# A change to a kernel

A Trainium2 kernel in Tile. Each change is traced through the code before it is run; then its result is given, and at the end why.

## The inputs

From the reference program:

~~~python
D_MODEL = 1024
BATCH = 1
SEQ = 256
DEPTH = 1
N_MIXERS = 2
D_RNN = 1280
LRU_BLOCKS = 16
LRU_BLOCK_W = D_RNN // LRU_BLOCKS
CONV_W = 4
LRU_C = 8.0
N_HEADS = 16
N_KV_HEADS = 4
HEAD_DIM = 64
GROUP = N_HEADS // N_KV_HEADS
WINDOW = 128
ATT_BLOCK = WINDOW
Q_DIM = N_HEADS * HEAD_DIM
KV_DIM = N_KV_HEADS * HEAD_DIM
QKV_DIM = Q_DIM + 2 * KV_DIM
N_GROUPS = 4
EXPERTS_PER_GROUP = 8
N_EXPERTS = N_GROUPS * EXPERTS_PER_GROUP
TOP_K = 2
D_EXPERT = 512
MOE_BLOCK = 128
ALPHA = (2 * DEPTH) ** 0.25
BETA = (8 * DEPTH) ** -0.25
LN_EPS = 1e-5
N_REC_LAYERS = (DEPTH + N_MIXERS - 1) // N_MIXERS
N_ATT_LAYERS = DEPTH // N_MIXERS
DEPTH_2 = 2
ALPHA_2 = (2 * DEPTH_2) ** 0.25
BETA_2 = (8 * DEPTH_2) ** -0.25
N_A = (DEPTH_2 + 1) // 2
N_B = DEPTH_2 // 2
D_FF = 2816
ML_HEADS = 4
ML_DQK = D_MODEL // (2 * ML_HEADS)
ML_DV = D_MODEL // ML_HEADS
ML_QK = ML_HEADS * ML_DQK
ML_PROJ = 2 * ML_QK + 2 * D_MODEL + 4 * ML_HEADS
CHUNK = 64
N_Q_HEADS = D_MODEL // HEAD_DIM
BLOCK = 128
def setup_inputs(seed=0):
    out = dict(first_inputs(seed))
    for name, value in second_inputs(seed + 1).items():
        if name != "x":
            out[name + "_2"] = value
    return out
def setup_inputs(seed=0):
    import zlib
    import numpy as np
    out = dict(_drawn_inputs(seed))
    spreads = {}
    factors = {'rec_conv_b': 2.821,
     'rec_b_r': 34.006,
     'rec_b_i': 26.102,
     'moe_b_group': 4.853,
     'moe_b_expert': 4.93,
     'ml_norm_g_2': 26.488,
     'at_sink_2': 31.648}
    for name, (base, spread) in spreads.items():
        noise = np.random.default_rng([zlib.crc32(name.encode()), seed]).standard_normal(out[name].shape)
        drawn = base * np.exp(spread * noise) if base else spread * noise
        out[name] = __import__('jax').numpy.asarray(drawn.astype(out[name].dtype))
    for name, factor in factors.items():
        out[name] = (out[name] * factor).astype(out[name].dtype)
    return out
~~~

## The kernel

This version passes the check below. Parts that the changes do not touch are left out, as marked.

~~~python
import math
from contextlib import ExitStack
import numpy as np
import concourse.bass as bass
import concourse.tile as tile
from concourse import mybir
F32 = mybir.dt.float32
F16 = mybir.dt.float16
I32 = mybir.dt.int32
AF = mybir.ActivationFunctionType
OP = mybir.AluOpType
AX = mybir.AxisListType.X
P = 128
S = 256
D = 1024
KD = D // P
NT = S // P
# ... lines 18 to 22 left out
D_EXP = 512
# ... lines 24 to 29 left out
EPS = 1e-5
ALPHA1 = 2.0 ** 0.25
ALPHA2 = 4.0 ** 0.25
WIN = 128
BIG = 1e30
SW = 256.0
SX = 16.0
SH = 4.0
SY = 4.0
CE = 2048
GATE_PAIRS = [[kt for kt in range(CT)
               if any((kt * P) // BW <= n <= (kt * P + P - 1) // BW
                      for n in range((m * P) // BW, (m * P + P - 1) // BW + 1))]
              for m in range(CT)]
N_PAIRS = sum(len(x) for x in GATE_PAIRS)
GATE_M_PER_CHUNK = 5
GATE_COLS = max(sum(len(x) for x in GATE_PAIRS[m:m + GATE_M_PER_CHUNK])
                for m in range(0, CT, GATE_M_PER_CHUNK)) * P
class Stream:
    def __init__(self, nc, spool, hpool, ns, nh):
        self.nc, self.spool, self.hpool = nc, spool, hpool
        self.cap = {"s": ns, "h": nh}
        self.live = {"s": [], "h": []}
        self.chunks = []
        self.stage = {}
        self.pair = {}
        self.dma_at = 0
# ... lines 57 to 62 stand in the diff
    def _slot(self, pool, c, dtype):
        live = self.live[pool]
        while live and live[0][1]:
            live.pop(0)
        if len(live) >= self.cap[pool]:
            return None
        live.append([c, False])
        if pool == "s":
            return self.spool.tile([P, CE], F32, tag="w", name=f"ws{c}")
        if dtype == F32:
            return self.hpool.tile([P, CE], F32, tag="wp", name=f"wm{c}")
        return self.hpool.tile([P, 2, CE], F16, tag="wp", name=f"wp{c}")
    def _free(self, pool, c):
        for e in self.live[pool]:
            if e[0] == c:
                e[1] = True
    def loads(self):
        while self.dma_at < len(self.chunks):
            c = self.dma_at
# ... lines 82 to 93 stand in the diff
            return False
        ap, cols, kind, pool = self.chunks[c]
        if kind == "raw":
            self.prep_at += 1
            return True
        if c not in self.stage:
            self.loads()
            if c not in self.stage:
                return False
        t = self._slot("h", c, F16)
        if t is None:
            return False
        w = self.stage.pop(c)
        scale = kind
        h = cols // 2
        for a, b in ((0, h), (h, cols)):
            self.nc.scalar.activation(t[:, 0, a:b], w[:, a:b], AF.Copy, scale=scale)
            self.nc.vector.scalar_tensor_tensor(t[:, 1, a:b], w[:, a:b], scale, t[:, 0, a:b],
                                                op0=OP.mult, op1=OP.subtract)
        self.pair[c] = t
        self._free(pool, c)
        self.prep_at += 1
        return True
    def pump(self, n=1):
        self.loads()
        if not self.hold:
            for _ in range(n):
                if self.prep_at >= self.limit or not self.prep_one():
                    break
        self.loads()
    def get(self, c):
        while self.prep_at <= c:
            if not self.prep_one():
                raise RuntimeError(f"chunk {c} cannot be had")
        self.loads()
        if self.chunks[c][2] == "raw":
            return self.stage[c]
        return self.pair[c]
# ... lines 132 to 138 stand in the diff
class Build:
    def __init__(self, tc, ins, out, ns=7, nh=7, stages=None):
        self.tc, self.nc, self.i, self.out = tc, tc.nc, ins, out
        self.ns, self.nh = ns, nh
        self.stages = stages
    def mm3(self, ps, w, x, first, last, swap=False):
        mm = self.nc.tensor.matmul
        wh, wl = w
        xh, xl = x
        a = ((wh, xh), (wl, xh), (wh, xl))
        for n, (l, r) in enumerate(a):
            mm(ps, l, r, start=first and n == 0, stop=last and n == 2)
    def run(self):
        with ExitStack() as ctx:
            tc, nc = self.tc, self.nc
            ctx.enter_context(tc.manual_schedule())
            self.cp = ctx.enter_context(tc.tile_pool(name="cp", bufs=1))
            self.act = ctx.enter_context(tc.tile_pool(name="act", bufs=1))
            sp = ctx.enter_context(tc.tile_pool(name="sp", bufs=self.ns))
            hp = ctx.enter_context(tc.tile_pool(name="hp", bufs=self.nh))
            self.pj = ctx.enter_context(tc.tile_pool(name="pj", bufs=4, space=bass.MemoryType.PSUM))
            self.po = ctx.enter_context(tc.tile_pool(name="po", bufs=1, space=bass.MemoryType.PSUM))
            self.st = Stream(nc, sp, hp, self.ns, self.nh)
            self.plan()
            self.consts()
            self.body()
    def bank(self, name):
        return self.pj.tile([P, 512], F32, tag="pj", name=name)
    def plan(self):
        st, i = self.st, self.i
        self.c = {}
        def seq(key, ap, kind):
            self.c[key] = [st.add(ap[n], ap.shape[-1], kind) for n in range(ap.shape[0])]
        self.c["x"] = [st.add(i["xt"], CE, "raw")]
        w = i["rec_in"]
        seq("rec_in_r", w[0:CT // 2], SW)
        self.c["gates"] = [st.add(i["rec_gate"][n], GATE_COLS, "raw") for n in range(i["rec_gate"].shape[0])]
        seq("rec_in_g", w[CT // 2:], SW)
        seq("rec_out", i["rec_out"], SW)
# ... lines 178 to 187 stand in the diff
            seq(("ffn_in", f), i["ffn_in"][f], SW)
            seq(("ffn_out", f), i["ffn_out"][f], SW)
            if f == 0:
                seq("ml_g", i["ml_g"], SW)
                seq("ml_qk", i["ml_qk"], SW)
                seq("ml_vo", i["ml_vo"], SW)
                seq("ml_out", i["ml_out"], SW)
            if f == 2:
                seq("at_qkv", i["at_qkv"], SW)
                seq("at_out", i["at_out"], SW)
    def const_tile(self, shape, dtype, name):
        return self.cp.tile(shape, dtype, name=name)
    def consts(self):
        nc, i = self.nc, self.i
        self.st.loads()
        jp = self.const_tile([P, P], I32, "jp")
        nc.gpsimd.iota(jp, pattern=[[1, P]], base=0, channel_multiplier=-1)
        self.ident = self.const_tile([P, P], F32, "ident")
        nc.vector.tensor_scalar(self.ident, jp, 0.0, None, op0=OP.is_equal)
        self.jp = jp
        self.rp = self.const_tile([P, 9, CT], F32, "rp")
        nc.scalar.dma_start(self.rp, i["rec_par"])
        self.lnc = self.const_tile([P, 2, 8, KD], F32, "lnc")
        nc.scalar.dma_start(self.lnc, i["ln_col"])
        self.lns = self.const_tile([P, 2, 8, KD], F32, "lns")
        nc.vector.tensor_scalar(self.lns, self.lnc, SX, None, op0=OP.mult)
        self.mhalf = self.const_tile([P, 1], F32, "mhalf")
        nc.gpsimd.memset(self.mhalf, -0.5)
        self.gb = self.const_tile([64, 2], F32, "gb")
        nc.scalar.dma_start(self.gb, i["ml_gb"])
# ... lines 218 to 225 stand in the diff
        self.lnr = t
    def rstd(self, out, var, eps):
        nc = self.nc
        nc.gpsimd.tensor_scalar_add(out, var, eps)
# ... lines 230 to 236 stand in the diff
        return r, mv
    def ln_stats(self, n, tt, r, make):
        nc = self.nc
        stt = self.act.tile([P, 2, 6], F32, tag="bst", bufs=2, name=f"bst{n}_{tt}")
        mv = self.act.tile([P, 3], F32, tag="mv", bufs=2, name=f"mv{n}_{tt}")
        for m in make:
            m()
        for h in range(2):
            nc.vector.bn_stats(stt[:, h], r[:, h * 512:(h + 1) * 512])
        nc.vector.bn_aggr(mv[:, 0:2], stt)
        return mv
    def ln_z(self, z, r, mv, eps):
        self.rstd(mv[:, 2:3], mv[:, 1:2], eps)
        for h in range(2):
            s = slice(h * 512, (h + 1) * 512)
            self.nc.vector.tensor_scalar(z[:, s], r[:, s], mv[:, 0:1], mv[:, 2:3], op0=OP.subtract, op1=OP.mult)
        return z
    def ln_t(self, n, tt, z, split=True):
        nc = self.nc
        tab = self.lns if split else self.lnc
        xs = self.act.tile([P, KD, P], F32, tag="xs", bufs=2, name=f"xs{n}_{tt}")
        t0 = tt * P
        ps = [self.po.tile([P, 512], F32, tag=f"po{tt}{h}", name=f"lt{n}_{tt}{h}") for h in range(2)]
        for h in range(2):
            for k in range(4):
                kk = 4 * h + k
                nc.tensor.transpose(ps[h][:, k * P:(k + 1) * P], z[:, kk * P:(kk + 1) * P], self.ident)
        for h in range(2):
            for k in range(4):
                kk = 4 * h + k
                src, g, b = ps[h][:, k * P:(k + 1) * P], tab[:, 0, n, kk:kk + 1], tab[:, 1, n, kk:kk + 1]
                if k == 3:
                    nc.scalar.activation(xs[:, kk, :], src, AF.Identity, scale=g, bias=b)
                else:
                    nc.vector.tensor_scalar(xs[:, kk, :], src, g, b, op0=OP.mult, op1=OP.add)
            if split:
                ks = slice(4 * h, 4 * h + 4)
                nc.scalar.activation(self.xh[:, ks, t0:t0 + P], xs[:, ks, :], AF.Copy)
        if split:
            for h in range(2):
                ks = slice(4 * h, 4 * h + 4)
                nc.vector.tensor_tensor(self.xl[:, ks, t0:t0 + P], xs[:, ks, :], self.xh[:, ks, t0:t0 + P],
                                        op=OP.subtract)
        return xs
    def ln_x(self, tt, z):
        nc = self.nc
        nc.gpsimd.tensor_tensor(self.xa[:, tt], z, self.lnr[:, 0], op=OP.mult)
        nc.gpsimd.tensor_tensor(self.xa[:, tt], self.xa[:, tt], self.lnr[:, 1], op=OP.add)
    def ln_final(self, tt, r, mv, eps):
# ... lines 286 to 288 left out
        for s in sl:
            nc.vector.scalar_tensor_tensor(r[:, s], r[:, s], mv[:, 0:1], self.lnr[:, 0, s], op0=OP.subtract, op1=OP.mult)
        for n, s in enumerate(sl):
            nc.vector.scalar_tensor_tensor(r[:, s], r[:, s], mv[:, 2:3], self.lnr[:, 1, s], op0=OP.mult, op1=OP.add)
            (nc.sync, nc.scalar)[n].dma_start(self.out[tt * P:(tt + 1) * P, s], r[:, s])
    def x3(self, k, ts=slice(0, S)):
        return self.xh[:, k, ts], self.xl[:, k, ts]
    def wpair(self, t, a, b):
        return t[:, 0, a:b], t[:, 1, a:b]
    def out_proj(self, n, key, yh, yl, nk, scale, alpha, fill, split=True, final=False, order=None, hooks={}):
        nc, st = self.nc, self.st
        ids = self.c[key]
        lead = min(6, nk - 1)
        po = [[self.po.tile([P, 512], F32, tag=f"po{t}{h}", name=f"po{n}_{t}{h}") for h in range(2)] for t in range(2)]
        used = {}
        def step(t, k):
            c = ids[k // 2]
            w = st.get(c)
            o = (k % 2) * D
# ... lines 308 to 310 left out
            used[c] = used.get(c, 0) + 1
# ... lines 312 to 345 left out
        st.hold = False
# ... lines 347 to 352 left out
    def rglru(self):
        nc, st, i = self.nc, self.st, self.i
        with ExitStack() as ctx:
            wk = ctx.enter_context(self.tc.tile_pool(name="rg", bufs=2))
            xc = wk.tile([P, CT, S], F32, bufs=1, name="xc")
            aa = wk.tile([P, CT, S], F32, bufs=1, name="aa")
            vv = wk.tile([P, CT, S], F32, bufs=1, name="vv")
            mm_ = wk.tile([P, CT, S], F32, bufs=1, name="mm_")
            self.ln_rows(0)
            self.router_consts()
            cw, cb, br, bi, lam = 0, 4, 5, 6, 7
            xw = st.get(self.c["x"][0]).rearrange("p (k s) -> p k s", k=KD)
            for h in range(2):
                s = slice(4 * h, 4 * h + 4)
                nc.scalar.activation(self.xh[:, s], xw[:, s], AF.Copy, scale=SX)
                nc.vector.scalar_tensor_tensor(self.xl[:, s], xw[:, s], SX, self.xh[:, s], op0=OP.mult,
# ... lines 369 to 371 left out
            def proj(key, m, pump=True):
                c = self.c[key][m // 2]
                w = st.get(c)
                p = self.bank(f"pr{key}{m}")
                for k in range(KD):
                    a = ((m % 2) * KD + k) * P
                    self.mm3(p[:, :S], self.wpair(w, a, a + P), xp(k), k == 0, k == KD - 1)
# ... lines 379 to 383 left out
            st.get(self.c["rec_in_r"][0])
            rp = self.rp
            g = wk.tile([P, 6, CT], F32, bufs=1, name="rgp")
# ... lines 387 to 394 left out
            xrp = [wk.tile([P, S + 4], F32, bufs=1, name=f"xrp{n}") for n in range(3)]
# ... lines 396 to 399 left out
            def gate(m):
                c = self.c["gates"][m // GATE_M_PER_CHUNK]
                w = st.get(c)
                n0 = sum(len(GATE_PAIRS[q]) for q in range(m - m % GATE_M_PER_CHUNK, m))
                p = self.bank(f"pg{m}")
                for gi in range(2):
                    cc = self.c["gates"][gi * 2 + m // GATE_M_PER_CHUNK]
                    w = st.get(cc)
# ... lines 408 to 445 left out
            yb = {}
            def mix(m):
                nc.vector.tensor_tensor(vv[:, m], vv[:, m], mm_[:, m], op=OP.mult)
                nc.vector.tensor_tensor_scan(vv[:, m], aa[:, m], vv[:, m], 0.0, op0=OP.mult, op1=OP.add)
                yb[m] = wk.tile([P, S], F32, name=f"yy{m}", tag="ti")
                nc.vector.scalar_tensor_tensor(yb[m], vv[:, m], 0.5 * SY, gl[m], op0=OP.mult, op1=OP.mult)
                nc.scalar.activation(yh[:, m], yb[m], AF.Copy)
            def low(m):
                nc.vector.tensor_tensor(yl[:, m], yb[m], yh[:, m], op=OP.subtract)
# ... lines 455 to 457 left out
            yy = mm_.bitcast(F16)
# ... lines 459 to 469 left out
            self.xs = {}
            def fill(tt, part, xs):
                self.xs[tt] = xs
                if part == 1:
                    return
                for k in range(KD):
                    nc.tensor.matmul(self.logits[:, tt * 36:tt * 36 + 36], xs[:, k], self.wr[:, k], start=k == 0,
                                     stop=k == KD - 1)
            self.wr = self.act.tile([P, KD, 36], F32, name="wr")
            nc.scalar.dma_start(self.wr, i["moe_r"])
            self.out_proj(0, "rec_out", yh, yl, CT, SY * SW, ALPHA1, fill, split=False)
    def softplus(self, pool, z, shape, name):
        nc = self.nc
        t = [pool.tile(shape, F32, bufs=1, name=f"{name}{n}") for n in range(4)]
# ... lines 484 to 488 left out
        V = nc.vector
        V.scalar_tensor_tensor(t[0], z, -1.0, z, op0=OP.mult, op1=OP.max)
        nc.scalar.activation(t[0], t[0], AF.Exp, scale=-1.0)
        V.tensor_scalar(t[1], t[0], 2.0, None, op0=OP.add)
        V.reciprocal(t[1], t[1])
        V.tensor_tensor(t[0], t[0], t[1], op=OP.mult)
        V.tensor_tensor(t[1], t[0], t[0], op=OP.mult)
# ... lines 496 to 498 left out
        V.scalar_tensor_tensor(t[2], t[2], 2.0, t[0], op0=OP.add, op1=OP.mult)
    def router_consts(self):
        nc = self.nc
        V = nc.vector
        T = lambda shape, name: self.cp.tile(shape, F32, name=name)
# ... lines 504 to 508 left out
        V.tensor_scalar(self.j32, self.jf, float(CAP), None, op0=OP.mult)
# ... lines 510 to 512 left out
        V.tensor_scalar(self.tri, self.jp, 0.0, None, op0=OP.is_gt)
# ... lines 514 to 517 left out
    def router(self, wk):
        nc = self.nc
        T = lambda shape, name: wk.tile(shape, F32, bufs=1, name=name)
        V = nc.vector
# ... lines 522 to 552 left out
        V.tensor_tensor(ge, G, gm.to_broadcast([P, NT, 4]), op=OP.subtract)
# ... lines 554 to 562 left out
        V.scalar_tensor_tensor(sl, ov, 1e6, sl, op0=OP.mult, op1=OP.add)
        slot = T([P, NT, 2], "slot")
# ... lines 565 to 567 left out
                V.scalar_tensor_tensor(tmp[:, 2 * n + t], M[:, n, t], 1.0, sl[:, t], op0=OP.mult, op1=OP.mult,
                                       accum_out=slot[:, t, n:n + 1])
        def gates():
            gg = T([P, NT, 1], "gg")
            V.tensor_reduce(gg, ge, axis=AX, op=OP.add)
            V.reciprocal(gg, gg)
            V.tensor_scalar(gt[:, :, 0:1], gt[:, :, 1:2], 1.0, None, op0=OP.add)
            V.reciprocal(gt[:, :, 0:1], gt[:, :, 0:1])
            V.tensor_tensor(gt[:, :, 0:1], gt[:, :, 0:1], gg, op=OP.mult)
            V.tensor_tensor(gt[:, :, 1:2], gt[:, :, 1:2], gt[:, :, 0:1], op=OP.mult)
        def spill():
            gov, gov2, cnt = T([P, NT, 32], "gov"), T([P, NT, 32], "gov2"), T([P, 1], "cnt")
            for n, d in enumerate((gov, gov2)):
                V.tensor_tensor(d, M[:, n], ov, op=OP.mult)
            V.tensor_tensor(ov, gov, gov2, op=OP.add)
            V.tensor_reduce(cnt, ov, axis=mybir.AxisListType.XY, op=OP.add)
            for n, d in enumerate((gov, gov2)):
                V.tensor_tensor(d, d, gt[:, :, n:n + 1].to_broadcast([P, NT, 32]), op=OP.mult)
            V.tensor_tensor(gov, gov, gov2, op=OP.add)
            pf = self.bank("flag")
            nc.tensor.matmul(pf[:, 0:1], ones, cnt, start=True, stop=True)
            flag = wk.tile([P, 1], I32, bufs=1, name="flag")
            V.tensor_copy(flag, pf[:, 0:1])
            return gov, flag
        return slot, gt, gates, spill
    def moe(self, fill):
        nc, st, i = self.nc, self.st, self.i
# ... lines 595 to 608 stand in the diff
                og = wk.tile([P, NT, P], F32, name=f"og{q}", tag="og")
                t2 = wk.tile([P, NT, P], F32, name=f"ot{q}", tag="ot")
                for t in range(NT):
                    V.tensor_scalar(og[:, t], jq, sq[:, q, t, 0:1], None, op0=OP.is_equal)
                    V.tensor_scalar(t2[:, t], jq, sq[:, q, t, 1:2], None, op0=OP.is_equal)
                V.tensor_tensor(oh, og, t2, op=OP.add)
                xg = wk.tile([P, KD, P], F32, name=f"xg{q}", tag="xg")
                for h in range(2):
                    p = self.bank(f"xg{q}_{h}")
                    for k in range(4):
                        kk = 4 * h + k
                        for t in range(NT):
                            nc.tensor.matmul(p[:, k * P:(k + 1) * P], self.xa[:, t, kk * P:(kk + 1) * P], oh[:, t],
                                             start=t == 0, stop=t == NT - 1)
                    V.tensor_copy(xg[:, 4 * h:4 * h + 4], p.rearrange("p (k s) -> p k s", k=4))
                if q == 0:
                    gates()
                for t in range(NT):
                    V.tensor_scalar(og[:, t], og[:, t], gt[:, t, 0:1], None, op0=OP.mult)
                    V.scalar_tensor_tensor(og[:, t], t2[:, t], gt[:, t, 1:2], og[:, t], op0=OP.mult, op1=OP.add)
                p = self.bank(f"st{q}")
                for t in range(NT):
                    nc.tensor.transpose(p[:, t * P:(t + 1) * P], og[:, t], self.ident)
                sT = wk.tile([P, S], F32, name=f"sT{q}", tag="sT")
                nc.scalar.activation(sT, p[:, :S], AF.Copy)
                return xg, sT
            def quad_in(q, xg):
                hp = {}
                for m in ("w1", "w3"):
                    hp[m] = self.bank(f"h{m}{q}")
                for h in range(2):
                    for m in ("w1", "w3"):
                        ws = [st.get(self.c["moe"][q, m, h, e]) for e in range(4)]
                        for k in range(4):
                            for e in range(4):
                                r = slice(e * CAP, (e + 1) * CAP)
                                nc.tensor.matmul(hp[m][r, :], xg[:, 4 * h + k, r], ws[e][:, k * 512:(k + 1) * 512],
                                                 start=h == 0 and k == 0, stop=h == 1 and k == 3)
# ... lines 647 to 653 stand in the diff
            def quad_t(q, hd):
# ... lines 655 to 661 stand in the diff
                yp = [self.po.tile([P, 512], F32, tag=f"po0{n}", name=f"yp{q}_{n}") for n in range(2)]
                for h in range(2):
                    ws = [st.get(self.c["moe"][q, "w2", h, e]) for e in range(4)]
                    for k in range(2):
                        for n in range(2):
                            for e in range(4):
                                r = slice(e * CAP, (e + 1) * CAP)
                                nc.tensor.matmul(yp[n][r, :], hT[:, 2 * h + k, r],
                                                 ws[e][:, k * D + n * 512:k * D + n * 512 + 512],
                                                 start=h == 0 and k == 0, stop=h == 1 and k == 1)
# ... lines 672 to 678 stand in the diff
            def combine(q, y, sT):
                last = q == nq - 1
                for t in range(NT):
                    for n in range(2):
                        c = self.po.tile([P, 512], F32, tag=f"po1{n}", name=f"cb{q}_{t}{n}")
                        s = slice(n * 512, (n + 1) * 512)
                        nc.tensor.matmul(c, sT[:, t * P:(t + 1) * P], y[:, s], start=True, stop=True)
                        V.tensor_tensor(acc[:, t, s], acc[:, t, s], c, op=OP.add)
            nxt = select(0)
            prev = None
# ... lines 689 to 698 stand in the diff
                    combine(*prev)
                hT = quad_t(q, hd)
# ... lines 701 to 708 stand in the diff
            st.prep_one()
            self.ln_t(1, 0, zs[0])
            self.ln_x(0, zs[0])
            st.prep_one()
            fill(0, 0, None)
            mv = self.ln_stats(1, 1, acc[:, 1], [])
            self.ln_z(zs[1], acc[:, 1], mv, EPS)
            st.prep_one()
            self.ln_t(1, 1, zs[1])
            self.ln_x(1, zs[1])
            st.prep_one()
            st.hold = False
# ... lines 721 to 735 stand in the diff
                    ps = self.bank(f"ovp{f}")
                    for n_, m in enumerate(("w1", "w3")):
                        for h in range(2):
                            src = flat[m][:, h, :].rearrange("p (k c) -> p k c", k=4)[:, :, f * P:(f + 1) * P]
                            nc.sync.dma_start(wb[h].rearrange("p (k c) -> p k c", k=4), src)
                        for t in range(NT):
                            for k in range(KD):
                                nc.tensor.matmul(ps[:, n_ * S + t * P:n_ * S + (t + 1) * P],
                                                 wb[k // 4][:, (k % 4) * P:(k % 4 + 1) * P], self.xs[t][:, k],
                                                 start=k == 0, stop=k == KD - 1)
                    nc.scalar.activation(sg, ps[:, :S], AF.Silu)
                    V.tensor_tensor(hT[:, f], sg, ps[:, S:], op=OP.mult)
                for nn in range(2):
                    ps = [self.bank(f"ovo{nn}{t}") for t in range(NT)]
                    for f in range(4):
                        nc.sync.dma_start(wb[f % 2], flat["w2"][:, f // 2, (f % 2) * D + nn * 512:(f % 2) * D + nn * 512 + 512])
                        for t in range(NT):
                            nc.tensor.matmul(ps[t], hT[:, f, t * P:(t + 1) * P], wb[f % 2], start=f == 0, stop=f == 3)
                    for t in range(NT):
                        s = slice(nn * 512, nn * 512 + 512)
                        V.scalar_tensor_tensor(acc[:, t, s], ps[t], gov[:, t, 0:1], acc[:, t, s], op0=OP.mult, op1=OP.add)
                V.tensor_copy(g2[:, :, 0:N_EXP - 1], gov[:, :, 1:N_EXP])
                V.tensor_copy(gov[:, :, 0:N_EXP - 1], g2[:, :, 0:N_EXP - 1])
    def ffn_fill(self, f):
        st = self.st
        self.__dict__.setdefault("jb", {})
        def fill(tt, part, xs):
            for j in range(2 * part, 2 * part + 2):
                w = st.get(self.c["ffn_in", f][j])
                if tt == 0:
                    self.jb[f, j] = self.bank(f"j{f}_{j}")
                for a in range(2):
                    self.ffn_mm(self.jb[f, j], w, a, slice(tt * P, (tt + 1) * P))
                if tt == 1:
# ... lines 770 to 773 left out
    def ffn_mm(self, p, w, a, ts):
        for k in range(KD):
            o = (k * 2 + a) * P
            self.mm3(p[:, a * S + ts.start:a * S + ts.stop], self.wpair(w, o, o + P), self.x3(k, ts), k == 0,
                     k == KD - 1)
    def ffn(self, f, n, nfill, final=False):
        nc, st = self.nc, self.st
        with ExitStack() as ctx:
            wk = ctx.enter_context(self.tc.tile_pool(name=f"ff{f}", bufs=3))
            self.ln_rows(n)
            hh = wk.tile([P, NF, S], F16, bufs=1, name=f"hh{f}")
            hl = wk.tile([P, NF, S], F16, bufs=1, name=f"hl{f}")
            inv = 1.0 / (SX * SW)
            hv = {}
            def evac(j, p):
                sg = wk.tile([P, S], F32, name=f"sg{f}_{j}", tag="sg")
                nc.scalar.activation(sg, p[:, :S], AF.Silu, scale=inv)
                hv[j] = wk.tile([P, S], F32, name=f"hv{f}_{j}", tag="hv")
                nc.vector.scalar_tensor_tensor(hv[j], p[:, S:], SH * inv, sg, op0=OP.mult, op1=OP.mult)
# ... lines 793 to 797 left out
            for j in range(NF):
# ... lines 799 to 802 left out
                w = st.get(c)
                p = self.bank(f"j{f}_{j}")
# ... lines 805 to 811 left out
    def ml_fill(self):
        st = self.st
        self.mb = {}
        def fill(tt, part, xs):
            ts = slice(tt * P, (tt + 1) * P)
            if tt == 0:
                for n in (0, 1) if part == 0 else (2, 3):
                    self.mb[n] = self.bank(f"mb{n}")
            if part == 0:
                c = self.c["ml_g"][0]
                w = st.get(c)
                for a in range(2):
                    for k in range(KD):
                        o = (k * 2 + a) * 64
                        self.mm3(self.mb[0][0:64, a * S + tt * P:a * S + (tt + 1) * P], self.wpair(w, o, o + 64),
                                 self.x3(k, ts), k == 0, k == KD - 1)
                if tt == 1:
                    st.done(c)
                    self.ml_gates()
            for m in (0, 1) if part == 0 else (2, 3, 4, 5):
                self.qk_mm(self.mb[1 + m // 2], m, ts, "ml_qk", tt == 1)
        return fill
    def ml_gates(self):
        V = self.nc.vector
# ... lines 836 to 841 left out
        self.st.hold = True
    def qk_mm(self, p, m, ts, key, last):
        st = self.st
        c = self.c[key][m // 2]
        w = st.get(c)
        b = (m % 2) * S
        for k in range(KD):
            o = ((m % 2) * KD + k) * P
            self.mm3(p[:, b + ts.start:b + ts.stop], self.wpair(w, o, o + P), self.x3(k, ts), k == 0, k == KD - 1)
# ... lines 851 to 853 left out
    def mlstm(self, n, nfill):
        nc, st, i = self.nc, self.st, self.i
        V = nc.vector
        inv = 1.0 / (SX * SW)
        with ExitStack() as ctx:
            wk = ctx.enter_context(self.tc.tile_pool(name="ml", bufs=2))
            self.ln_rows(n)
            one = lambda shape, name, dtype=F32: wk.tile(shape, dtype, bufs=1, name=name)
            ng = one([P, D], "ng")
            nc.gpsimd.dma_start(ng, i["ml_ng"].to_broadcast([P, D]))
            yh = one([P, KD, S], "myh", F16)
            yl = one([P, KD, S], "myl", F16)
# ... lines 866 to 881 left out
            ks = inv * (D // (2 * H)) ** -0.5
# ... lines 883 to 897 left out
            def tok_proj(h, j):
                c = self.c["ml_vo"][2 * h + j]
                w = st.get(c)
                p = self.bank(f"vo{h}{j}")
                for t in range(NT):
                    for k in range(KD):
                        self.mm3(p[:, t * DV:(t + 1) * DV], self.x3(k, slice(t * P, (t + 1) * P)),
                                 self.wpair(w, k * DV, (k + 1) * DV), k == 0, k == KD - 1)
# ... lines 906 to 916 left out
            def emit_w(h):
# ... lines 918 to 938 left out
                for d in range(2):
                    for t in range(NT):
                        V.tensor_tensor(w[:, d, t], w[:, d, t], ps[:, t * S + t * P:t * S + t * P + P], op=OP.mult)
                    s, tt = (0, 1) if d == 0 else (1, 0)
                    V.tensor_tensor(w[:, d, 2], w[:, d, 2], ps[:, s * S + tt * P:s * S + tt * P + P], op=OP.mult)
# ... lines 944 to 1021 left out
            self.out_proj(n, "ml_out", yh, yl, KD, SY * SW, ALPHA2, nfill, order=order,
                          hooks={4: lambda: emit_y(H - 2, hn2), 8: lambda: emit_y(H - 1, hn)})
    def at_fill(self):
        self.ab = {}
        def fill(tt, part, xs):
            ts = slice(tt * P, (tt + 1) * P)
            for m in range(4 * part, 4 * part + 4):
                if tt == 0 and m % 2 == 0:
                    self.ab[m // 2] = self.bank(f"ab{m}")
                self.qk_mm(self.ab[m // 2], m, ts, "at_qkv", tt == 1)
        return fill
    def attention(self, n, nfill):
        nc, st, i = self.nc, self.st, self.i
        V = nc.vector
        inv = 1.0 / (SX * SW)
        NPR = NQ // 2
        with ExitStack() as ctx:
            wk = ctx.enter_context(self.tc.tile_pool(name="at", bufs=2))
            self.ln_rows(n)
            one = lambda shape, name, dtype=F32: wk.tile(shape, dtype, bufs=1, name=name)
# ... lines 1042 to 1045 left out
            oh = one([P, KD, S], "aoh", F16)
            ol = one([P, KD, S], "aol", F16)
# ... lines 1048 to 1052 left out
            V.tensor_scalar(nv, nd, -(WIN + 0.5), -1e33, op0=OP.is_lt, op1=OP.mult)
            V.tensor_tensor(nd, nd, nv, op=OP.add)
            def evac_qk(dst, p, scale):
                nc.scalar.activation(dst, p.rearrange("p (h s) -> p h s", h=2), AF.Copy, scale=scale)
            qs = inv * HD ** -0.5
            evac_qk(kT, self.ab[0], inv)
            for m2 in range(3):
                evac_qk(qT[:, 2 * m2:2 * m2 + 2], self.ab[m2 + 1], qs)
            def q_proj(m2):
                p = self.bank(f"aq{m2}")
                for m in range(2 * m2 + 2, 2 * m2 + 4):
                    self.qk_mm(p, m, slice(0, S), "at_qkv", True)
                evac_qk(qT[:, 2 * m2:2 * m2 + 2], p, qs)
            def v_proj():
                c = self.c["at_qkv"][5]
                w = st.get(c)
                p = self.bank("av")
                for t in range(NT):
                    for k in range(KD):
                        self.mm3(p[:, t * S:(t + 1) * S], self.x3(k, slice(t * P, (t + 1) * P)),
                                 self.wpair(w, k * S, (k + 1) * S), k == 0, k == KD - 1)
                st.done(c)
                st.pump(2)
                nc.scalar.activation(vv, p.rearrange("p (t d) -> p t d", t=NT), AF.Copy, scale=inv)
            def heads(pr):
                kt, x = divmod(pr, 4)
                return 8 * kt + x, 8 * kt + 4 + x
# ... lines 1080 to 1086 stand in the diff
                for a, hd in enumerate(heads(pr)):
                    nc.gpsimd.tensor_scalar(bt[:, a], nd, 2.0 ** (-8.0 * (hd + 1) / NQ), None, op0=OP.mult)
                ps = {}
                for a in range(2):
                    ps[a] = self.po.tile([P, 512], F32, tag=f"po{pr % 2}{a}", name=f"asc{pr}{a}")
                for t in range(NT):
                    for a in range(2):
                        r = slice(a * HD, (a + 1) * HD)
                        nc.tensor.matmul(ps[a][:, t * S:(t + 1) * S], qT[r, pr, t * P:(t + 1) * P], kT[r, kt],
                                         start=True, stop=True)
                for t in range(NT):
                    for a in range(2):
                        V.tensor_tensor_reduce(e[:, t, a], ps[a][:, t * S:(t + 1) * S],
                                               bt[:, a, (1 - t) * P:(1 - t) * P + S], 1.0, -3e38, op0=OP.add,
                                               op1=OP.max, accum_out=sm[:, 0, 2 * t + a:2 * t + a + 1])
                V.tensor_tensor(sm[:, 0], sm[:, 0], sk[:, pr], op=OP.max)
                V.tensor_tensor(sm[:, 2], sk[:, pr], sm[:, 0], op=OP.subtract)
                V.tensor_scalar(sm[:, 1], sm[:, 0], -1.0, None, op0=OP.mult)
                nc.scalar.activation(sm[:, 3], sm[:, 2], AF.Exp)
                for t in range(NT):
                    for a in range(2):
                        c = 2 * t + a
                        nc.scalar.activation(e[:, t, a], e[:, t, a], AF.Exp, bias=sm[:, 1, c:c + 1],
                                             accum_out=sm[:, 4, c:c + 1])
                E_[pr], R_[pr] = e, sm
            DG = {}
            def diag(pr):
# ... lines 1114 to 1120 left out
            def turn(pr):
                e, dg = E_.pop(pr), DG.pop(pr)
                for a in range(2):
# ... lines 1124 to 1128 left out
                    x = wk.tile([P, NT, S], F32, name=f"apT{pr}{a}", tag="apT", bufs=4)
# ... lines 1130 to 1175 left out
            self.out_proj(n, "at_out", oh, ol, KD, SY * SW, ALPHA2, nfill,
                          hooks={0: lambda: tail(0), 2: lambda: tail(1), 5: lambda: tail(2)})
    def body(self):
        self.rglru()
        self.moe(self.ffn_fill(0))
# ... lines 1181 to 1186 left out
def tiles(w, cols=P):
# ... lines 1188 to 1197 left out
def layout(x, rec_w_in, rec_conv_w, rec_conv_b, rec_w_r, rec_b_r, rec_w_i, rec_b_i, rec_lambda, rec_w_out,
# ... lines 1199 to 1204 left out
    o["xt"] = x.T.reshape(KD, P, S).transpose(1, 0, 2).reshape(P, KD * S)
    o["x_tok"] = x.reshape(NT, P, D).transpose(1, 0, 2)
# ... lines 1207 to 1226 left out
    o["moe_r"] = np.concatenate([np.asarray(moe_w_group)[0], np.asarray(moe_w_expert)[0]], 1).reshape(
        KD, P, 36).transpose(1, 0, 2)
    o["moe_rb"] = np.concatenate([np.asarray(moe_b_group)[0], np.asarray(moe_b_expert)[0]])[None]
    for n, w in (("w1", moe_w1), ("w3", moe_w3)):
        o["moe_" + n] = np.asarray(w)[0].reshape(N_EXP, 2, 4, P, D_EXP).transpose(0, 1, 3, 2, 4).reshape(
            N_EXP, 2, P, CE)
    o["moe_w2"] = np.asarray(moe_w2)[0].reshape(N_EXP, 2, 2, P, D).transpose(0, 1, 3, 2, 4).reshape(N_EXP, 2, P, CE)
    g = np.concatenate([np.asarray(ln_g)[0], np.asarray(ln_g_2).reshape(6, D)])
    b = np.concatenate([np.asarray(ln_b)[0], np.asarray(ln_b_2).reshape(6, D)])
    gb = np.stack([g, b])
    o["ln_col"] = gb.reshape(2, 8, KD, P).transpose(3, 0, 1, 2)
    o["ln_row"] = gb.transpose(1, 0, 2)
    wi = np.asarray(ffn_w_in_2).reshape(4, KD, P, 2, NF, P)
    o["ffn_in"] = wi.transpose(0, 4, 2, 1, 3, 5).reshape(4, NF, P, CE)
    o["ffn_out"] = np.stack([rows2(w) for w in np.asarray(ffn_w_out_2).reshape(4, D_FF, D)])
    w = np.asarray(ml_w_in_2)[0]
    nqk = D // 2
    o["ml_qk"] = pack2(tiles(w[:, :2 * nqk]))
    v, og = tiles(w[:, 2 * nqk:2 * nqk + D], DV), tiles(w[:, 2 * nqk + D:2 * nqk + 2 * D], DV)
    o["ml_vo"] = np.stack([v, og], 1).reshape(2 * H, P, CE)
    wg = w[:, 2 * nqk + 2 * D:].reshape(KD, P, 4, H)
    gw = np.zeros((P, KD, 2, 64), f)
# ... lines 1249 to 1254 left out
    o["ml_g"] = gw.reshape(1, P, KD * 2 * 64)
# ... lines 1256 to 1259 left out
    order = [hd for pr in range(NQ // 2) for hd in (8 * (pr // 4) + pr % 4, 8 * (pr // 4) + 4 + pr % 4)]
    wq = w[:, :D].reshape(D, NQ, HD)[:, order].reshape(D, D)
    wk, wv = w[:, D:D + S], w[:, D + S:]
    qkv = np.concatenate([pack2(tiles(wk)), pack2(tiles(wq)), tiles(wv, S).reshape(1, P, CE)])
    o["at_qkv"] = qkv
    o["at_out"] = rows2(np.asarray(at_w_out_2)[0].reshape(NQ, HD, D)[order].reshape(D, D))
# ... lines 1266 to 1268 left out
def kernel(**inputs):
# ... lines 1270 to 1275 left out
    out = nc.dram_tensor("out_0_dram", (S, D), F32, kind="ExternalOutput").ap()
# ... lines 1277 to 1279 left out
    return r.results[0]["out_0_dram"].reshape(1, S, D)
~~~

## The check

Each version is built for the chip and then run in the instruction-level simulator with its race detector on. The run must end, and the outputs must be finite and agree with the reference within bounds. A version can fail by a data race, a semaphore race, a deadlock, NaN or inf, wrong values, a read of memory that it has not written, or a refusal by the build. The simulator fills memory that was never written with NaN and refuses most reads of bytes that still belong to an earlier tile. Tile gives a tile its slot at its first write; tiles of one tag take their slots in the order in which the code first writes them, while other ready work may be reordered; a deadlock over slots is found when the kernel is built.

## Change 1, to the kernel above

~~~diff
--- before.py
+++ after.py
@@ -57,6 +57,7 @@
         self.prep_at = 0
         self.hold = False
         self.limit = 0
+        self.given = {}
     def add(self, ap, cols, kind, pool="s"):
         self.chunks.append((ap, cols, kind, pool))
         return len(self.chunks) - 1
@@ -82,12 +83,15 @@
             ap, cols, kind, pool = self.chunks[c]
             if pool == "h" and any(x[2] != "raw" for x in self.chunks[self.prep_at:c]):
                 return
-            t = self._slot(pool, c, F32)
+            t = self.given.get(pool) if pool not in self.cap else self._slot(pool, c, F32)
             if t is None:
                 return
             self.stage[c] = t
             self.nc.sync.dma_start(t[:, :cols], ap)
             self.dma_at += 1
+    def give(self, name, ap):
+        self.given[name] = ap
+        self.loads()
     def prep_one(self):
         c = self.prep_at
         if c >= len(self.chunks):
@@ -132,7 +136,8 @@
     def done(self, c):
         if self.chunks[c][2] == "raw":
             self.stage.pop(c, None)
-            self._free(self.chunks[c][3], c)
+            if self.chunks[c][3] in self.cap:
+                self._free(self.chunks[c][3], c)
         else:
             self.pair.pop(c, None)
             self._free("h", c)
@@ -178,10 +183,13 @@
         n = 0
         self.c["moe"] = {}
         cyc = ["s"] * self.ns + ["h"] * self.nh
+        first = cyc + ["hx", "acc", "xhl", "y", "r", "lnr"]
         for q in range(N_EXP // 4):
             for m, h in (("w1", 0), ("w3", 0), ("w1", 1), ("w3", 1), ("w2", 0), ("w2", 1)):
                 for e in range(4):
-                    self.c["moe"][q, m, h, e] = st.add(i["moe_" + m][4 * q + e, h], CE, "raw", cyc[n % len(cyc)])
+                    self.c["moe"][q, m, h, e] = st.add(i["moe_" + m][4 * q + e, h], CE, "raw",
+                                                             first[n] if n < len(first) else
+                                                             cyc[(n - len(first)) % len(cyc)])
                     n += 1
         self.moe_first, self.moe_last = self.c["moe"][0, "w1", 0, 0], len(st.chunks) - 1
         for f in range(4):
@@ -218,8 +226,10 @@
         self.sk = self.const_tile([P, NQ // 2, 4], F32, "sk")
         self.xa = self.act.tile([P, NT, D], F32, name="xa")
         nc.scalar.dma_start(self.xa, i["x_tok"])
-        self.xh = self.act.tile([P, KD, S], F16, name="xh")
-        self.xl = self.act.tile([P, KD, S], F16, name="xl")
+        self.xhl = self.act.tile([P, CE], F32, name="xhl")
+        xhl = self.xhl.bitcast(F16).rearrange("p (a k s) -> p a k s", a=2, k=KD)
+        self.xh, self.xl = xhl[:, 0], xhl[:, 1]
+        self.rr = self.act.tile([P, NT, D], F32, name="rr")
     def ln_rows(self, n):
         t = self.act.tile([P, 2, D], F32, tag="lnr", name=f"lnr{n}")
         self.nc.gpsimd.dma_start(t, self.i["ln_row"][n:n + 1].to_broadcast([P, 2, D]))
@@ -230,7 +240,7 @@
         nc.gpsimd.tensor_tensor(out, out, self.mhalf.to_broadcast(list(out.shape)), op=OP.pow)
     def ln_a(self, n, tt, src, rc):
         nc = self.nc
-        r = self.act.tile([P, D], F32, tag="r", bufs=2, name=f"r{n}_{tt}")
+        r = self.rr[:, tt]
         mv = self.ln_stats(n, tt, r, [
             lambda h=h: nc.vector.scalar_tensor_tensor(r[:, h * 512:(h + 1) * 512], self.xa[:, tt, h * 512:(h + 1) * 512],
                                                        rc, src[h], op0=OP.mult, op1=OP.add) for h in range(2)])
@@ -595,14 +605,20 @@
         V = nc.vector
         with ExitStack() as ctx:
             wk = ctx.enter_context(self.tc.tile_pool(name="mo", bufs=2))
+            flat = lambda t: t.rearrange("p a b -> p (a b)")
+            acc = wk.tile([P, NT, D], F32, bufs=1, name="acc")
+            yb = wk.tile([P, 2, D], F32, bufs=1, name="yb")
+            hx = wk.tile([P, 4, D_EXP], F32, bufs=1, name="hx")
             slot, gt, gates, spill = self.router(wk)
-            acc = wk.tile([P, NT, D], F32, bufs=1, name="acc")
+            lnr = self.act.tile([P, 2, D], F32, tag="lnr", name="lnrw")
+            for n, t in (("hx", flat(hx)), ("acc", flat(acc)), ("xhl", self.xhl), ("y", flat(yb)), ("r", flat(self.rr)),
+                         ("lnr", flat(lnr))):
+                st.give(n, t)
             nq = N_EXP // 4
             jq = self.jq
             sq = wk.tile([P, nq, NT, 2], F32, bufs=1, name="sq")
             for q in range(nq):
                 V.tensor_scalar(sq[:, q], slot, float(-P * q), None, op0=OP.add)
-            self.ln_rows(1)
             nc.scalar.dma_start(self.sk, i["at_sink"].to_broadcast([P, NQ // 2, 4]))
             def select(q):
                 oh = wk.tile([P, NT, P], F32, name=f"oh{q}", tag="oh")
@@ -647,7 +663,7 @@
                         for e in range(4):
                             st.done(self.c["moe"][q, m, h, e])
                         st.loads()
-                hd = wk.tile([P, D_EXP], F32, name=f"hd{q}", tag="hd")
+                hd = hx[:, q % 2]
                 nc.scalar.activation(hd, hp["w1"], AF.Silu)
                 V.tensor_tensor(hd, hd, hp["w3"], op=OP.mult)
                 return hd
@@ -655,7 +671,7 @@
                 p = self.bank(f"ht{q}")
                 for k in range(4):
                     nc.tensor.transpose(p[:, k * P:(k + 1) * P], hd[:, k * P:(k + 1) * P], self.ident)
-                hT = wk.tile([P, 4, P], F32, name=f"hT{q}", tag="hT")
+                hT = hx[:, 2 + q % 2].rearrange("p (k s) -> p k s", k=4)
                 nc.scalar.activation(hT, p.rearrange("p (k s) -> p k s", k=4), AF.Copy)
                 return hT
             def quad_out(q, hT, sT):
@@ -672,7 +688,7 @@
                     for e in range(4):
                         st.done(self.c["moe"][q, "w2", h, e])
                     st.loads()
-                y = wk.tile([P, D], F32, name=f"y{q}", tag="y")
+                y = yb[:, q % 2]
                 for n in range(2):
                     nc.scalar.activation(y[:, n * 512:(n + 1) * 512], yp[n], AF.Copy)
                 return y
@@ -689,10 +705,6 @@
             for q in range(nq):
                 xg, sT = nxt
                 hd = quad_in(q, xg)
-                if q == 0:
-                    V.tensor_scalar(acc, self.xa, ALPHA1, None, op0=OP.mult)
-                    gov, flag = spill()
-                    self.overflow(wk, acc, gov, flag)
                 if q + 1 < nq:
                     nxt = select(q + 1)
                 if prev:
@@ -701,8 +713,14 @@
                 if q == nq - 1:
                     st.limit = len(st.chunks)
                 prev = (q, quad_out(q, hT, sT), sT)
+                if q == 0:
+                    V.tensor_scalar(acc, self.xa, ALPHA1, None, op0=OP.mult)
+                    gov, flag = spill()
+                    self.overflow(wk, acc, hx, yb, gov, flag)
+                if q == 3:
+                    self.ln_rows(1)
             combine(*prev)
-            zs = [self.act.tile([P, D], F32, tag="r", bufs=2, name=f"mz{t}") for t in range(NT)]
+            zs = [self.rr[:, t] for t in range(NT)]
             st.hold = True
             mv = self.ln_stats(1, 0, acc[:, 0], [])
             self.ln_z(zs[0], acc[:, 0], mv, EPS)
@@ -721,15 +739,15 @@
             fill(0, 1, None)
             fill(1, 0, None)
             fill(1, 1, None)
-    def overflow(self, wk, acc, gov, flag):
+    def overflow(self, wk, acc, hx, yb, gov, flag):
         nc, i = self.nc, self.i
         V = nc.vector
         n = nc.values_load(flag[0:1, 0:1], min_val=0, max_val=2 * S)
         with self.tc.If(n > 0):
-            hT = wk.tile([P, 4, S], F32, tag="y", name="ovh")
+            hT = yb[:, 1].rearrange("p (k s) -> p k s", k=4)
             sg = wk.tile([P, S], F32, tag="sT", name="ovs")
             g2 = wk.tile([P, NT, N_EXP], F32, bufs=1, name="ovg")
-            wb = [wk.tile([P, 512], F32, tag=g, name="ovw" + g) for g in ("hd", "hT")]
+            wb = [hx[:, 1], hx[:, 3]]
             with self.tc.For_i(0, N_EXP, 1) as e:
                 flat = {m: i["moe_" + m][bass.ds(e, 1)].rearrange("a h p c -> p (a h) c") for m in ("w1", "w3", "w2")}
                 for f in range(4):
@@ -1080,7 +1098,10 @@
             E_, R_, PT = {}, {}, {}
             def score(pr):
                 kt = pr // 4
-                e = self.act.tile([P, D], F32, tag="xs" if pr % 2 else "r", bufs=2, name=f"ae{pr}")
+                if pr % 2:
+                    e = self.act.tile([P, D], F32, tag="xs", bufs=2, name=f"ae{pr}")
+                else:
+                    e = self.rr[:, pr // 2 % 2]
                 e = e.rearrange("p (t a s) -> p t a s", t=NT, a=2)
                 sm = wk.tile([P, 6, 4], F32, name=f"asm{pr}", tag="asm", bufs=4)
                 bt = wk.tile([P, 2, 3 * P], F32, name=f"abt{pr}", tag="abt")
~~~

### Trace

1. Hunks in order.
 - `self.given = {}`: a new dictionary.
 - `loads`: a pool name outside `cap` takes its tile from `given`; new `give`.
 - `done`: skips `_free` for those names.
 - `plan`: MoE chunks 14 to 19 go to `hx, acc, xhl, y, r, lnr`; the cycle of `s` and `h` restarts at chunk 20.
 - `consts`: `xh` and `xl` become halves of one F32 tile `xhl`; a persistent `rr` replaces tag `r`.
 - `ln_a`: `r = self.rr[:, tt]`.
 - `moe` head: `acc`, `yb`, `hx` and `lnrw` are made and given; `ln_rows(1)` leaves.
 - `quad_in`, `quad_t`, `quad_out`: `hd`, `hT`, `y` become slices of `hx` and `yb`.
 - `moe` loop: the acc seed, `spill` and `overflow` move from after `quad_in(0)` to after `quad_out(0)`; `ln_rows(1)` goes to q == 3.
 - `zs`: slices of `rr`.
 - `overflow`: `hT` is in `yb[:, 1]`, `wb` is `hx[:, 1]` and `hx[:, 3]`; `sg` keeps tag `sT`.
 - `score`: even `pr` uses `rr[:, pr // 2 % 2]`.

2. Can the loads stall for ever on a name not yet given? With ns = nh = 7, chunks 0 to 6 are `s`, 7 to 13 `h`, 14 `hx`, 15 `acc`, 16 `xhl`, 17 `y`, 18 `r`, 19 `lnr`. `given.get(pool)` is None until `moe` begins, so `loads` returns at chunk 14. The six `st.give(n, t)` calls precede `select(0)` and `quad_in(0)`, and each calls `self.loads()`. Chunks 14 to 19 are staged there once 0 to 13 are. Chunk 20 wants an `s` slot; the `done` calls after h = 0 mark chunks 0 to 7 free, and the following `st.loads()` takes 20 to 26 into `s` and 27 into `h`. `get(20)` comes in `quad_out(0)`, later. This ordering serves every first-quad get.

3. Are the shapes right for the DMA? `t[:, :cols]` needs [P, 2048] F32. `hx` is 4 x 512, `acc`, `yb`, `rr` and `lnr` are 2 x 1024, `xhl` is [P, CE]. All are 2048 F32 columns in SBUF. The F16 view of `xhl` has 4096 columns, `a=2, k=8, s=256`, which matches. Good.

4. Does a weight chunk get overwritten before its matmuls? q = 0: chunk 14 (w3, h1, e2) in `hx` and 15 (w3, h1, e3) in `acc` are read by `quad_in(0)`. `hd = hx[:, 0]` is written by the Silu after the matmuls in program order, and Tile tracks the write after read. Chunk 17 (w2, h0, e1) is in `yb`; `y = yb[:, 0]` is written after the `yp` matmuls.
 One question: `quad_t(0)` writes `hT` into `hx[:, 2]`, also after `quad_in(0)`. The acc seed stands after `quad_out(0)`, past chunk 15's readers. No overwrite comes early.

5. `xhl`, `rr` and `lnr`: `out_proj(0, ..., split=False)` leaves `xh` and `xl` unwritten at the end of rglru, and the DMA of chunk 16 is traced after every rglru read. `ln_t(1, ...)` writes `xh` and `xl` again before the FFN fill reads them. `lnrw` shares tag `lnr`; its readers are in `quad_out(0)`, and `ln_rows(1)` at q = 3 comes later. `ln_x(0, zs[0])` then reads lnr1. Nothing stale is read.

6. What is live at the moved `overflow`? Tag `sT`, pool `mo`, `bufs=2`, no override. Writers: `sT = wk.tile([P, S], F32, name=f"sT{q}", tag="sT")`, written by `nc.scalar.activation(sT, p[:, :S], AF.Copy)`, and `sg = wk.tile([P, S], F32, tag="sT", name="ovs")`, written by `nc.scalar.activation(sg, ps[:, :S], AF.Silu)`.
 Before the change, at q = 0: `select(0)` writes sT0 in the first slot; `quad_in(0)`; `overflow` writes ovs in the second; then `select(1)` writes sT1 once ovs is released. At most two were live.
 After the change: `select(0)` writes sT0; `quad_in(0)`; `nxt = select(1)` writes sT1, and both slots are held; `quad_t(0)`; `quad_out(0)`, where `prev = (q, quad_out(q, hT, sT), sT)` keeps sT0; then `overflow` wants a third slot for ovs.

7. Could sT0 be released first? Its only reader is `nc.tensor.matmul(c, sT[:, t * P:(t + 1) * P], y[:, s], ...)` in `combine`, and `combine(*prev)` for q = 0 stands in the q = 1 trip, after `overflow`. Could scheduling move it ahead? The matmul alone does not touch `acc`, so its first pair (t = 0, n = 0 and 1) might be free. But tags `po10` and `po11` live in pool `po` with `bufs=1`: the t = 1 matmuls need those banks released by `V.tensor_tensor(acc[:, t, s], acc[:, t, s], c, op=OP.add)` of t = 0.
 Those adds read and write `acc`, which `overflow` writes with `V.scalar_tensor_tensor(acc[:, t, s], ps[t], gov..., ...)`. So the adds wait for the If block, the t = 1 matmuls wait for the adds, and sT0's release waits for the t = 1 matmuls.

8. Could sT1 be released first? Its reader is `combine` of q = 1, which runs in the q = 2 trip and also adds into `acc`. It stands behind the same block. So the If block waits for an `sT` slot, and both holders wait for the block: a cycle. It does not depend on the runtime `flag`, since the block's instructions are placed at build time either way.

9. The remaining places. `overflow` uses `yb[:, 1]`, `hx[:, 1]` and `hx[:, 3]` while q = 0 holds `y` in `yb[:, 0]`; hd1 in `hx[:, 1]` comes later. These do not clash. The old `hd` and `hT` tags were handled by the new slices; `sT` was not. In `score`, pr 0, 2, 4, 6 alternate `rr` halves; pr 4 rewrites pr 0's half, whose reader `turn(0)` has its call order in left-out lines, so that stays open.

10. Weighing: steps 6 to 8 give three tiles of one two-slot tag, with both holders' last readers behind the third's block. That holds on every schedule and is met while the kernel is built, before any numeric result. The forecast is a slot deadlock reported at build.

Verdict before the run: it deadlocks (chance of passing: 5 in 100).

### Result

The version deadlocked.

~~~text
DeadlockException: Deadlock detected!
Tile ovs_1627 (needed by I-1626, BassTileConditionalBlock from kernel.py::746) is waiting for a slot of tag 'sT' of pool 'mo' (bufs=2); all of that tag's slots are held by sT0_1411, sT1_1545.
If the tiles on a line above must be live at the same time, raise bufs= for their tag or give some of them another tag.
  line 1298, in kernel: with tile.TileContext(nc) as tc:
~~~

## Trying a fix

Steps 6 to 8 found this fault. The message's ovs_1627, needed by the conditional block I-1626, is step 6's third tile of tag 'sT' (bufs=2); sT0_1411 and sT1_1545 are its holders, whose last readers stand behind that block. The dead `hx[:, 0]` can hold `sg` without a slot.

~~~diff
--- before.py
+++ after.py
@@ -746,5 +746,5 @@
         with self.tc.If(n > 0):
             hT = yb[:, 1].rearrange("p (k s) -> p k s", k=4)
-            sg = wk.tile([P, S], F32, tag="sT", name="ovs")
+            sg = hx[:, 0, 0:S]
             g2 = wk.tile([P, NT, N_EXP], F32, bufs=1, name="ovg")
             wb = [hx[:, 1], hx[:, 3]]
~~~

The block no longer asks for an 'sT' slot, so the cycle is gone and no SBUF is added. `hd0` in `hx[:, 0]` was last read by the transposes of `quad_t(0)`, and `hd2` writes there only at q = 2; `wb` keeps to `hx[:, 1]` and `hx[:, 3]`. `ovg` has its own tag. The risk left is a fault of the large change, such as space or the shared `xhl`, that the deadlock hid. Chance of passing: 84 in 100.

The patched version passed the check.

The run confirms that the patched version passes the build and the simulator's check; it was not run on a chip. The patch cures the fault: `sg` needs no slot, and the moved `overflow` stays where the change put it. Half of `hx[:, 0]` is now tied to the block, so the write of hd2 must come after it; the write of hd1 in `hx[:, 1]` already had to, because `wb` uses that slice. The printed result does not say whether the block's body ran.

## Why change 1 failed

The deciding rule is that a tile's first write waits while live tiles hold all slots of its tag. It comes from the message and from the code's `bufs=2`, and the check's text adds that such a deadlock is found when the kernel is built.

Before the change the call order protected these lines: `overflow` stood ahead of `select(q + 1)`, so one `sT` slot was still free for `sg`.

On a chip. The build stops while the instructions are being ordered, so no program exists and nothing reaches a chip.

The trace in hindsight. The forecast was right, and steps 6 to 8 decided it and hold. Step 9 left open whether pr 4 rewrites pr 0's half of `rr` before `turn(0)` has read it, because the call order is in left-out lines; the patched version keeps the printed lines, and its pass raises no objection to them. Step 5's statement that rglru's `out_proj` leaves `xh` and `xl` unwritten likely rests in part on left-out lines of `out_proj`, with `split=False` as its printed support.

To carry over. When a block that allocates from a shared tag moves past another first write of that tag, such as the one in `select(q + 1)`, recount the live tiles of that tag at its new place against `bufs`, and check whether the holders' last readers depend on the block.
